# A change to a kernel

A Trainium2 kernel in Tile for eight cores. Each change is traced through the code before it is run; then its result is given, and at the end why.

## The inputs

From the reference program:

~~~python
D_MODEL = 1024
BATCH = 1
SEQ = 1024
DEPTH = 1
DN_HEADS = 8
DN_DK = 128
DN_DV = 128
DN_CONV = 4
DN_CHUNK = 64
DIL_GROUPS = ((128, 1), (512, 4), (2048, 16))
DIL_HEADS = 4
DIL_DH = 128
ATT_BLOCK = 128
NORM_EPS = 1e-6
N_DIL = len(DIL_GROUPS)
DN_QK_W = DN_HEADS * DN_DK
DN_V_W = DN_HEADS * DN_DV
DIL_W = DIL_HEADS * DIL_DH
PROJ_SIZES = (DN_QK_W, DN_QK_W, DN_V_W, DN_V_W, DN_HEADS, DN_HEADS,
              N_DIL * DIL_W, N_DIL * DIL_W, N_DIL * DIL_W, DIL_W, D_MODEL, D_MODEL)
PROJ_W = sum(PROJ_SIZES)
kernel_name = "hybrid_deltanet_dilated_alibi_block"
_drawn_inputs = setup_float32
def setup_float32(seed: int = 0) -> dict:
    key = jax.random.key(0)
    ks = jax.random.split(key, 12)
    f32 = jnp.float32
    x = jax.random.normal(ks[0], (BATCH, SEQ, D_MODEL), f32)
    norm_w = 1.0 + 0.01 * jax.random.normal(ks[1], (DEPTH, D_MODEL), f32)
    w_in = jax.random.normal(ks[2], (DEPTH, D_MODEL, PROJ_W), f32) * D_MODEL ** -0.5
    conv_w = jax.random.normal(ks[3], (DEPTH, DN_CONV, 2 * DN_QK_W + DN_V_W), f32) * DN_CONV ** -0.5
    a_log = jnp.log(jax.random.uniform(ks[4], (DEPTH, DN_HEADS), f32, 1.0, 16.0))
    dt = jnp.exp(jax.random.uniform(ks[5], (DEPTH, DN_HEADS), f32, np.log(1e-3), np.log(1e-1)))
    dt_bias = dt + jnp.log(-jnp.expm1(-dt))
    dn_norm_w = 1.0 + 0.01 * jax.random.normal(ks[6], (DEPTH, DN_DV), f32)
    w_o_dn = jax.random.normal(ks[7], (DEPTH, DN_V_W, D_MODEL), f32) * DN_V_W ** -0.5
    w_o_dil = jax.random.normal(ks[8], (DEPTH, DIL_W, D_MODEL), f32) * DIL_W ** -0.5
    w_out = jax.random.normal(ks[9], (DEPTH, D_MODEL, D_MODEL), f32) * D_MODEL ** -0.5
    final_norm_w = 1.0 + 0.01 * jax.random.normal(ks[10], (D_MODEL,), f32)
    return {"x": x, "norm_w": norm_w, "w_in": w_in, "conv_w": conv_w, "a_log": a_log,
            "dt_bias": dt_bias, "dn_norm_w": dn_norm_w, "w_o_dn": w_o_dn, "w_o_dil": w_o_dil,
            "w_out": w_out, "final_norm_w": final_norm_w}
def setup_float32(seed=0):
    import zlib
    import numpy as np
    out = dict(_drawn_inputs(seed))
    spreads = {}
    factors = {'norm_w': 8.0, 'dn_norm_w': 8.0, 'final_norm_w': 5.84}
    for name, (base, spread) in spreads.items():
        noise = np.random.default_rng([zlib.crc32(name.encode()), seed]).standard_normal(out[name].shape)
        drawn = base * np.exp(spread * noise) if base else spread * noise
        out[name] = __import__('jax').numpy.asarray(drawn.astype(out[name].dtype))
    for name, factor in factors.items():
        out[name] = (out[name] * factor).astype(out[name].dtype)
    return out
def setup_inputs():
    return {k: jnp.asarray(v).astype(jnp.bfloat16) for k, v in setup_float32(0).items()}
~~~

## The kernel

This version passes the check below. Parts that the changes do not touch are left out, as marked.

~~~python
import numpy as np
import concourse.bass as bass
from concourse import mybir
BF = mybir.dt.bfloat16
F32 = mybir.dt.float32
F16 = mybir.dt.float16
ACTF = mybir.ActivationFunctionType
ALU = mybir.AluOpType
AX = mybir.AxisListType
EPS = 1e-6
C_QA, C_KA, C_VA, C_ZA, C_BA = 0, 1024, 2048, 3072, 4096
C_QB, C_KB, C_VB, C_ZB, C_GA, C_GB = 4112, 5648, 7184, 8720, 9232, 10256
LEVELS = (2, 4, 8, 16, 32, 64)
def input_shard_spec():
    return {"x": (None, ("core_a", "core_b", "hbm"), None)}
def _tables():
    import ml_dtypes
    bf = ml_dtypes.bfloat16
    t = np.arange(128)
    ident = np.eye(128, dtype=np.float32)
    minc = (t[:, None] <= t[None, :]).astype(np.float32)
    msx = (t[:, None] > t[None, :]).astype(np.float32)
# ... lines 23 to 28 left out
    for b in (1,) + LEVELS:
        i, j = t[:, None], t[None, :]
        lv.append(((i // (2 * b) == j // (2 * b)) & ((i // b) % 2 == 1) & ((j // b) % 2 == 0)).astype(np.uint16))
    cols = [lv[0]]
    for b, m in zip(LEVELS, lv[1:]):
        odd = np.arange(128).reshape(-1, 2, b)[:, 1].reshape(-1)
        cols.append(np.tile(m.T[:, odd], (1, 4)))
    masks = np.concatenate(cols, axis=1).astype(np.uint16)
    BIG = 1e30
    L = np.arange(128)
    d0 = np.zeros((2, 2, 128, 1152), np.float32)
    for par in range(2):
        base = np.array([2 * a + p for p in (par, 1 - par) for a in range(2)])
        k0 = (base[:, None] + 4 * np.arange(128)[None, :]).reshape(-1)
        k1 = np.concatenate([k0 + 512, (base[:, None] + 4 * np.arange(96, 128)[None, :]).reshape(-1)])
        for a in range(2):
            r = par + 2 * a
            dA = (r + 4 * L)[:, None] - k0[None, :]
            dB = (r + 4 * L + 512)[:, None] - k1[None, :]
            d = np.concatenate([dA, dB], axis=1)
            d0[par, a] = np.where((d >= 0) & (d <= 128), d, BIG)
    def g1(lq, lk):
        d = lq[:, None] - lk[None, :]
        return np.where((d >= 0) & (d <= 128), d, BIG)
    def g2(lq, lk):
        d = lq[:, None] - lk[None, :]
        ok = (d >= 0) & (d % 4 == 0) & (d // 4 <= 128)
        return np.where(ok, d // 4, BIG)
# ... lines 57 to 65 left out
def kernel(tc, ins, outs):
# ... lines 67 to 75 left out
    sl_d = nc.inline_tensor(slopes_np, "c_sl")
    pid = nc.partition_id()
    hd = nc.snap(pid // 2)
    par = nc.snap(pid % 2)
    NL = 1 + len(LEVELS)
    import contextlib
    es = contextlib.ExitStack()
    with es:
        const = es.enter_context(tc.sbuf_pool(name="const", bufs=1))
        big = es.enter_context(tc.sbuf_pool(name="big", bufs=1))
# ... lines 86 to 90 left out
        def PA(shape, dt=F32):
            return psA.tile(shape, dt, name="pa", tag="pa")
        def PB(shape, dt=F32):
            return psB.tile(shape, dt, name="pb", tag="pb")
        def PC(shape, dt=F32):
            return psC.tile(shape, dt, name="pc", tag="pc")
        xs = const.tile([128, 1024], BF, name="xs")
        sq = const.tile([128, 640], BF, name="sq")
        sqf = const.tile([128, 256], F32, name="sqf")
        mk = const.tile([128, 128 + (NL - 1) * 256], mybir.dt.uint16, name="mk")
        nw8 = const.tile([8, 128], BF, name="nw8")
        def load_cols(t, col, ks=slice(0, 8), eng=nc.sync):
            eng.dma_start(out=t, in_=w_in.rearrange("(k p) c -> p k c", p=128)[:, ks, col])
        dnww = big.tile([128, 4, 8, 128], BF, name="dnww", tag="dnw")
        wk_a, wv_a, wq_a, wz_a = (dnww[:, i] for i in range(4))
        wba = const.tile([128, 8, 16], BF, name="wba")
        cw = const.tile([128, 3, 4], BF, name="cw")
        hp = const.tile([128, 2], BF, name="hp")
        dnw = const.tile([128, 1], BF, name="dnw_")
        warm = const.tile([128, 1], F32, name="warm")
        XH = 640
        nc.sync.dma_start(out=xs[:, 0:XH], in_=x[:, 0:XH])
        nc.sync.dma_start(out=xs[:, XH:1024], in_=x[:, XH:1024])
        nc.vector.memset(warm[:], 0.0)
        nc.scalar.activation(warm[:], warm[:], ACTF.Softplus)
        nc.sync.dma_start(out=sq[:, 0:256], in_=sq_d[:, 0:256])
        nc.sync.dma_start(out=nw8[:], in_=ins["norm_w"][0].rearrange("(k p) -> k p", p=128))
        load_cols(wk_a, bass.ds(C_KA + pid * 128, 128))
        load_cols(wv_a[:, 0:4], bass.ds(C_VA + pid * 128, 128), slice(0, 4))
        def load_cw(i):
            nc.sync.dma_start(out=cw[:, i, :], in_=ins["conv_w"][0].rearrange("j c -> c j")[bass.ds(pid * 128 + i * 1024, 128), :])
        load_cw(1)
        attw = big.tile([128, 10, 8, 128], BF, name="attw", tag="attw")
        d0 = const.tile([128, 2, 1152], BF, name="d0")
        d12 = const.tile([128, 768], BF, name="d12")
        slope = const.tile([128, 3], F32, name="slope")
        def loads():
            load_cols(wba[:], slice(C_BA, C_BA + 16))
            nc.sync.dma_start(out=hp[:, 0:1], in_=ins["a_log"][0:1, bass.ds(pid, 1)].to_broadcast([128, 1]))
            nc.sync.dma_start(out=hp[:, 1:2], in_=ins["dt_bias"][0:1, bass.ds(pid, 1)].to_broadcast([128, 1]))
            load_cols(wv_a[:, 4:8], bass.ds(C_VA + pid * 128, 128), slice(4, 8))
            nc.sync.dma_start(out=sq[:, 256:640], in_=sq_d[:, 256:640])
            nc.sync.dma_start(out=sqf[:], in_=sqf_d[:, :])
            load_cw(2)
            load_cw(0)
            nc.sync.dma_start(out=dnw[:], in_=ins["dn_norm_w"].rearrange("o c -> c o"))
            nc.sync.dma_start(out=mk[:], in_=mk_d[:, :])
            load_cols(wq_a, bass.ds(C_QA + pid * 128, 128))
            load_cols(attw[:, 3], bass.ds(C_KB + hd * 128, 128))
            load_cols(attw[:, 6], bass.ds(C_VB + hd * 128, 128))
            load_cols(attw[:, 0], bass.ds(C_QB + hd * 128, 128))
            for g in (1, 2):
                load_cols(attw[:, 3 + g], bass.ds(C_KB + g * 512 + hd * 128, 128))
                load_cols(attw[:, g], bass.ds(C_QB + g * 512 + hd * 128, 128))
            for a in range(2):
                nc.sync.dma_start(out=d0[:, a, :], in_=d0_d[bass.ds(par, 1), a].rearrange("o p f -> (o p) f"))
            nc.sync.dma_start(out=d12[:], in_=d12_d[:, :])
            nc.sync.dma_start(out=slope[:], in_=sl_d[bass.ds(pid, 1)].rearrange("o p f -> (o p) f"))
            for g in (1, 2):
                load_cols(attw[:, 6 + g], bass.ds(C_VB + g * 512 + hd * 128, 128))
            load_cols(attw[:, 9], bass.ds(C_ZB + hd * 128, 128))
            load_cols(wz_a, bass.ds(C_ZA + pid * 128, 128))
        wqb, wkb, wvb, wzb = [attw[:, i] for i in range(3)], [attw[:, 3 + i] for i in range(3)], [attw[:, 6 + i] for i in range(3)], attw[:, 9]
        perm, ident, minc, msx, cmask = (sq[:, i * 128:(i + 1) * 128] for i in range(5))
        mincf, permTf = sqf[:, 0:128], sqf[:, 128:256]
        lvm = [mk[:, 0:128].unsqueeze(1).to_broadcast([128, 4, 128])] + [mk[:, 128 + i * 256:384 + i * 256] for i in range(NL - 1)]
        uk = wk.tile([128, 1032], BF, name="u", tag="u")
        uv = wk.tile([128, 1032], BF, name="u", tag="u")
        nc.gpsimd.memset(uk[:, 0:8], 0.0)
        nc.gpsimd.memset(uv[:, 0:8], 0.0)
        mh = const.tile([128, 16], F32, name="mh")
        nc.gpsimd.memset(mh[:], -0.5)
        wpow = const.tile([128, 1], F32, name="wpow")
        nc.gpsimd.memset(wpow[:], 1.0)
        nc.gpsimd.tensor_tensor(out=wpow[:], in0=wpow[:], in1=mh[:, 0:1], op=ALU.pow)
        ones = const.tile([128, 128], BF, name="ones")
        nc.gpsimd.memset(ones[:], 1.0)
        onesf = const.tile([128, 128], F32, name="onesf")
        nc.gpsimd.memset(onesf[:], 1.0)
        id16 = const.tile([128, 128], F16, name="id16")
        identb = ident.unsqueeze(1).to_broadcast([128, 4, 128])
        Tb = [big.tile([128, 4, 128], BF, name=f"Tb{hf}") for hf in range(2)]
        Qb = [[big.tile([128, 4, 128], BF, name=f"Qb{hf}_{i}") for i in range(NL - 1)] for hf in range(2)]
        def after(inst, prev):
            tc.add_manual_dep(inst.ins, prev.ins.name, mybir.DependencyInfo(mybir.DependencyClass.NoSync, mybir.DependencyReason.DATA), reason="order")
            return inst
        def rsqrt(dst, src, n):
            return nc.gpsimd.tensor_tensor(out=dst, in0=src, in1=mh[:, 0:n], op=ALU.pow)
        me = big.tile([128, 8, 128], F16, name="me")
        hT = big.tile([128, 8, 8, 128], F16, name="hT", tag="hT")
        def hs(k, hf):
            return hT[:, hf * 4:hf * 4 + 4, k, :]
        def v4(p):
            return p[:].rearrange("p (n t) -> p n t", n=4)
        nwf = const.tile([128, 8], F32, name="nwf")
        wz = const.tile([128, 512], BF, name="wz")
        nc.vector.memset(wz[:], 0.0)
        junkA = wk.tile([128, 1024], BF, name="junkA", tag="t2k")
        junkD = wk.tile([128, 1024], BF, name="junkD", tag="t2k")
        ss = const.tile([128, 3], F32, name="ss")
        rs = const.tile([128, 1], F32, name="rs")
        dgn = const.tile([128, 128], F16, name="dgn")
        def turn(j):
            pt = (PB if j % 2 == 0 else PC)([128, 2, 128])
            for k2 in range(2):
                k = 2 * j + k2
                nc.tensor.matmul(pt[:, k2, :], xs[:, k * 128:(k + 1) * 128], dgn[:], start=True, stop=True)
            return pt
        def evac(j, pt):
            if j % 2:
                for k2 in range(2):
                    k = 2 * j + k2
                    nc.scalar.activation(me[:, k, :], pt[:, k2, :], ACTF.Copy, scale=nwf[:, k:k + 1])
            else:
                nc.vector.tensor_tensor(out=me[:, 2 * j:2 * j + 2, :], in0=pt[:], in1=nwf[:, 2 * j:2 * j + 2].unsqueeze(2).to_broadcast([128, 2, 128]), op=ALU.mult)
        def idle(n, cols=512):
            for i in range(n):
                nc.tensor.matmul(pw[:, 0:cols], wz[:, 0:128], wz[:, 0:cols], start=True, stop=True)
        wbas = const.tile([128, 8, 2], BF, name="wbas")
        hpf = const.tile([128, 2], F32, name="hpf")
        ea = const.tile([128, 1], F32, name="ea")
        def conv(u, idx, dve=(), prev=None):
            acc = []
            last_i = None
            for hf in range(2):
                a = wk.tile([128, 512], F32, name="cacc", bufs=4)
                for i in range(4):
                    o = 5 + i + hf * 512
                    w = cwf[:, idx, i:i + 1]
                    if hf in dve:
                        if i == 0:
                            after(nc.vector.tensor_scalar(out=a[:], in0=u[:, o:o + 512], scalar1=w, scalar2=None, op0=ALU.mult), prev)
                        else:
                            nc.vector.scalar_tensor_tensor(out=a[:], in0=u[:, o:o + 512], scalar=w, in1=a[:], op0=ALU.mult, op1=ALU.add)
                        continue
                    m = a if i == 0 else wk.tile([128, 512], F32, name="cm", bufs=1)
                    last_i = nc.gpsimd.tensor_tensor(out=m[:], in0=u[:, o:o + 512], in1=w.to_broadcast([128, 512]), op=ALU.mult)
                    if i:
                        last_i = nc.gpsimd.tensor_tensor(out=a[:], in0=a[:], in1=m[:], op=ALU.add)
                acc.append(a)
            return acc, last_i
        def silu(acc, name, prev):
            s = big.tile([128, 1024], BF, name=f"s_{name}")
            for hf in range(2):
                th = wk.tile([128, 512], BF, name="th")
                after(nc.scalar.activation(th[:], acc[hf][:], ACTF.Tanh), prev[0])
                after(nc.vector.scalar_tensor_tensor(out=s[:, hf * 512:(hf + 1) * 512], in0=th[:], scalar=1.0, in1=acc[hf][:], op0=ALU.add, op1=ALU.mult), prev[1])
            return s
        def sumsq(s):
            s2 = wk.tile([128, 1024], BF, name="s2", tag="hx")
            p = PB([128, 8])
            for n in range(8):
                if n % 4 == 0:
                    nc.scalar.activation(s2[:, n * 128:n * 128 + 512], s[:, n * 128:n * 128 + 512], ACTF.Square)
                nc.tensor.matmul(p[:, n:n + 1], s2[:, n * 128:(n + 1) * 128], ones[:, 0:1], start=True, stop=True)
            return p
        def uview(u, hf):
            return u[:, 8 + hf * 512:520 + hf * 512].rearrange("p (n l c) -> p n l c", n=4, c=4)
        def cview(p):
            return p[:].rearrange("p (n c l) -> p n l c", n=4, c=4)
        kT = big.tile([128, 1024], BF, name="s_k")
        def kconv(hf):
            p = PA([128, 512])
            for i in range(4):
                o = 5 + i + hf * 512
                nc.tensor.matmul(p[:], dg[:, i, :], uk[:, o:o + 512], start=(i == 0), stop=(i == 3))
            return p, wk.tile([128, 512], BF, name="th")
        def ktanh(c):
            nc.scalar.activation(c[1][:], c[0][:], ACTF.Tanh)
        def ksilu(hf, p, th):
            nc.vector.scalar_tensor_tensor(out=kT[:, hf * 512:(hf + 1) * 512], in0=th[:], scalar=1.0, in1=p[:], op0=ALU.add, op1=ALU.mult)
        bap = const.tile([128, 8], F32, name="bap")
        beta = const.tile([128, 8], F32, name="beta")
        sp = const.tile([128, 8], F32, name="sp")
        nea = const.tile([128, 1], F32, name="nea")
        spb = sp[:].unsqueeze(2).to_broadcast([128, 8, 128])
        msg = big.tile([128, 8, 128], BF, name="msg")
        gam = big.tile([128, 8, 128], BF, name="gam")
        s2 = wk.tile([128, 1024], BF, name="s2", tag="hx")
        ssk = const.tile([128, 8], F32, name="ssk")
        cc_ = const.tile([128, 8], F32, name="cc_")
        NN = big.tile([128, 8, 128], BF, name="NN")
        cwf = const.tile([128, 3, 4], F32, name="cwf")
        dg = const.tile([128, 4, 128], BF, name="dg")
        U = [None, None]
        fills = Tb + Qb[0] + Qb[1]
        def fill(n):
            for t_ in fills[:n]:
                nc.vector.tensor_copy(out=t_[:], in_=identb)
            del fills[:n]
        def gamma_mm(hf):
            sl = slice(hf * 4, hf * 4 + 4)
            p = PB([128, 4, 128])
            nc.tensor.matmul(p[:], minc, msg[:, sl, :], start=True, stop=True)
            return p
        def kscale(hf):
            sl = slice(hf * 4, hf * 4 + 4)
            p = PC([128, 4])
            for n in range(4):
                nc.tensor.matmul(p[:, n:n + 1], s2[:, hf * 512 + n * 128:hf * 512 + (n + 1) * 128], ones[:, 0:1], start=True, stop=True)
            nc.vector.tensor_scalar(out=ssk[:, sl], in0=p[:], scalar1=EPS, scalar2=None, op0=ALU.add)
            rk2 = sm.tile([128, 4], F32, name="rk2")
            nc.vector.reciprocal(rk2[:], ssk[:, sl])
            nc.vector.scalar_tensor_tensor(out=cc_[:, sl], in0=rk2[:], scalar=-1.0, in1=beta[:, sl], op0=ALU.mult, op1=ALU.mult)
        def kk(hf):
            p = PC([128, 4, 128])
            for c in range(4):
                ts = slice((hf * 4 + c) * 128, (hf * 4 + c + 1) * 128)
                nc.tensor.matmul(p[:, c, :], kT[:, ts], kT[:, ts], start=True, stop=True)
            return p
        def tbase(hf, p):
            for c in range(4):
                n = hf * 4 + c
                nc.vector.scalar_tensor_tensor(out=NN[:, n, :], in0=p[:, c, :], scalar=cc_[:, n:n + 1], in1=gam[:, n, :], op0=ALU.mult, op1=ALU.mult)
            nc.vector.copy_predicated(out=Tb[hf][:], mask=lvm[0], data=NN[:, hf * 4:hf * 4 + 4, :])
        def ubase(hf):
            p = PB([128, 4, 128], BF)
            for c in range(4):
                nc.tensor.transpose(p[:, c, :], Tb[hf][:, c, :], ident)
            u = big.tile([128, 4, 128], BF, name=f"U{hf}")
            nc.scalar.copy(u[:], p[:])
            U[hf] = u
        def half(ap, b, par_):
            return ap.rearrange("p c (k e b) -> p (c k) e b", e=2, b=b)[:, :, par_, :]
        def halfc(ap, c, b, par_):
            return ap[:, c, :].rearrange("p (k e b) -> p k e b", e=2, b=b)[:, :, par_, :]
        def level(i, hf, part):
# ... lines 318 to 320 left out
            if part == 0:
                p = PB([128, 256])
                for c in range(4):
                    nc.tensor.matmul(p[:, c * 64:(c + 1) * 64].rearrange("p (k b) -> p k b", **sh), NN[:, hf * 4 + c, :], halfc(u, c, b, 1), start=True, stop=True)
                r_ = nc.vector.copy_predicated(out=half(q_[:], b, 1), mask=lvm[i].rearrange("p (k b) -> p k b", b=b), data=p[:].rearrange("p (k b) -> p k b", b=b))
                return r_
            p = PB([128, 256])
            for c in range(4):
                nc.tensor.matmul(p[:, c * 64:(c + 1) * 64].rearrange("p (k b) -> p k b", **sh), t[:, c, :], halfc(q_, c, b, 1), start=True, stop=True)
            tl_a = nc.scalar.copy(half(u[:], b, 1), p[:].rearrange("p (k b) -> p k b", b=b))
            if i < NL - 1:
                p = PB([128, 256])
                for c in range(4):
                    nc.tensor.matmul(p[:, c * 64:(c + 1) * 64].rearrange("p (k b) -> p k b", **sh), q_[:, c, :], halfc(t, c, b, 0), start=True, stop=True)
                if hf:
                    nc.vector.tensor_copy(out=half(t[:], b, 0), in_=p[:].rearrange("p (k b) -> p k b", b=b))
# ... lines 337 to 339 left out
        kb0 = big.tile([128, 2, 2, 256], F16, name="kb0")
        def kbproj(p, ks):
            for k in ks:
                nc.tensor.matmul(p[:], wkb[0][:, k, :], hTp[:, k].rearrange("p a l -> p (a l)"), start=(k == 0), stop=(k == 7))
        def proj(p, w, hf, ks):
            for k in ks:
                nc.tensor.matmul(v4(p), w[:, k, :], hs(k, hf), start=(k == 0), stop=(k == 7))
        hTp = big.tile([128, 8, 2, 256], F16, name="hTp")
        ET = mybir.EngineType
        syn = const.tile([1, 8, 16], BF, name="syn")
        RG = [list(range(8))]
        with tc.manual_schedule(engines={ET.PE, ET.Activation, ET.DVE, ET.Pool, ET.SP}):
            with tc.collective(replica_groups=RG, shared_outs=[hT[:]], sems=4) as cc:
                pw = psA.tile([128, 512], F32, name="pw", tag="pa")
                idle(7)
                nc.scalar.activation(junkA[:, 0:XH], xs[:, 0:XH], ACTF.Square, accum_out=ss[:, 0:1])
                nc.vector.scalar_tensor_tensor(out=junkD[:, XH:1024], in0=xs[:, XH:1024], scalar=1.0, in1=xs[:, XH:1024], op0=ALU.mult, op1=ALU.mult, accum_out=ss[:, 1:2])
                nc.vector.scalar_tensor_tensor(out=ss[:, 2:3], in0=ss[:, 0:1], scalar=1024 * EPS, in1=ss[:, 1:2], op0=ALU.add, op1=ALU.add)
                rsqrt(rs[:], ss[:, 2:3], 1)
                pn = PB([128, 8])
                nc.tensor.matmul(pn[:], nw8[:], ident[0:8, 0:8], start=True, stop=True)
                nc.vector.tensor_scalar(out=dgn[:], in0=perm, scalar1=rs[:], scalar2=None, op0=ALU.mult)
                nc.vector.tensor_scalar(out=nwf[:], in0=pn[:], scalar1=32.0, scalar2=None, op0=ALU.mult)
                idle(1)
                pt = [turn(j) for j in range(4)]
                for j in range(4):
                    evac(j, pt[j])
                idle(8)
                for j in range(4):
                    cc.remote_dma_broadcast_einops(hT[:, :, 2 * j:2 * j + 2, :].rearrange("p r k t -> p r (k t)"), me[:, 2 * j:2 * j + 2, :].rearrange("p k t -> p (k t)"), remote_sem=cc.sems[j], repeat="R p f -> S p R f")
                nc.gpsimd.tensor_copy(out=wba[:, 0, 0:1], in_=rs[:])
                loads()
                nc.gpsimd.tensor_scalar(out=cwf[:, 1, :], in0=cw[:, 1, :], scalar1=0.5, scalar2=None, op0=ALU.mult)
                for i in range(4):
                    nc.gpsimd.tensor_scalar(out=dg[:, i, :], in0=ident, scalar1=cwf[:, 1, i:i + 1], scalar2=None, op0=ALU.mult)
                nc.gpsimd.tensor_copy(out=id16[:], in_=ident)
                for j in range(4):
                    cc.wait_inc(cc.sems[j], 16, acquire=[hT[:, :, 2 * j:2 * j + 2, :]])
            for k in range(8):
                last_htp = nc.gpsimd.tensor_copy(out=hTp[:, k].rearrange("p a (n l) -> p n a l", n=8), in_=hT[:, :, k, :].rearrange("p n (a q l) -> p q n a l", a=2, q=2)[:, bass.ds(par, 1)].rearrange("p q n a l -> p (q n) a l"))
                if k == 5:
                    nc.gpsimd.tensor_copy(out=wbas[:], in_=wba[:].rearrange("p k (s h) -> p k s h", s=2)[:, :, :, bass.ds(pid, 1)].rearrange("p k s o -> p k (s o)"))
            for i in (2, 0):
                nc.gpsimd.tensor_scalar(out=cwf[:, i, :], in0=cw[:, i, :], scalar1=0.5, scalar2=None, op0=ALU.mult)
            nc.gpsimd.tensor_copy(out=syn[:, 0, :], in_=hTp[0:1, 7, 0, 0:16])
            fill(8)
            pk = [PA([128, 512]) for hf in range(2)]
            pv_ = [PC([128, 512]) for hf in range(2)]
            for j in range(2):
                for w, pp in ((wk_a, pk), (wv_a, pv_)):
                    for hf in range(2):
                        proj(pp[hf], w, hf, range(2 * j, 2 * j + 2))
            proj(pk[0], wk_a, 0, range(4, 8))
            proj(pk[1], wk_a, 1, range(4, 6))
            nc.scalar.copy(uview(uk, 0), cview(pk[0]))
            pba = PC([128, 8, 2])
            for n in range(8):
                for k in range(8):
                    nc.tensor.matmul(pba[:, n, :], hT[:, n, k, :], wbas[:, k, :], start=(k == 0), stop=(k == 7))
            nc.vector.tensor_copy(out=hpf[:], in_=hp[:])
            fill(6)
            nc.scalar.activation(sp[:], pba[:, :, 1], ACTF.Softplus, bias=hpf[:, 1:2])
            nc.vector.tensor_copy(out=bap[:], in_=pba[:, :, 0])
            nc.scalar.activation(ea[:], hpf[:, 0:1], ACTF.Exp)
            c0 = kconv(0)
            proj(pk[1], wk_a, 1, range(6, 8))
            pbe = PB([128, 8])
            nc.tensor.matmul(pbe[:], permTf, bap[:], start=True, stop=True)
            for hf in range(2):
                nc.vector.tensor_tensor(out=msg[:, hf * 4:hf * 4 + 4, :], in0=msx.unsqueeze(1).to_broadcast([128, 4, 128]), in1=spb[:, hf * 4:hf * 4 + 4, :], op=ALU.mult)
            nc.vector.tensor_scalar(out=nea[:], in0=ea[:], scalar1=-1.0, scalar2=None, op0=ALU.mult)
            g0 = gamma_mm(0)
            ktanh(c0)
            proj(pv_[0], wv_a, 0, range(4, 8))
            nc.scalar.activation(beta[:], pbe[:], ACTF.Tanh, scale=0.5)
            nc.vector.tensor_copy(out=uview(uk, 1), in_=cview(pk[1]))
            ksilu(0, *c0)
            nc.vector.tensor_scalar(out=beta[:], in0=beta[:], scalar1=0.5, scalar2=0.5, op0=ALU.mult, op1=ALU.add)
            nc.scalar.activation(gam[:, 0:4, :], g0[:], ACTF.Exp, scale=nea[:])
            nc.scalar.activation(s2[:, 0:512], kT[:, 0:512], ACTF.Square)
            kk0 = kk(0)
            c1 = kconv(1)
            kscale(0)
            nc.scalar.copy(uview(uv, 0), cview(pv_[0]))
            g1 = gamma_mm(1)
            proj(pv_[1], wv_a, 1, range(4, 8))
            pq = [PA([128, 512]) for hf in range(2)]
            nc.scalar.activation(gam[:, 4:8, :], g1[:], ACTF.Exp, scale=nea[:])
            ktanh(c1)
            tbase(0, kk0)
            nc.scalar.copy(uview(uv, 1), cview(pv_[1]))
            proj(pq[0], wq_a, 0, range(8))
            ubase(0)
            ksilu(1, *c1)
            nc.scalar.activation(s2[:, 512:1024], kT[:, 512:1024], ACTF.Square)
            uq = wk.tile([128, 1032], BF, name="u", tag="u")
            nc.gpsimd.memset(uq[:, 0:8], 0.0)
            nc.scalar.copy(uview(uq, 0), cview(pq[0]))
            proj(pq[1], wq_a, 1, range(0, 3))
            level(1, 0, 0)
            kk1 = kk(1)
            kscale(1)
            tbase(1, kk1)
            level(1, 0, 1)
            proj(pq[1], wq_a, 1, range(3, 8))
            level(2, 0, 0)
            nc.scalar.copy(uview(uq, 1), cview(pq[1]))
# ... lines 447 to 457 left out
            nc.scalar.copy(kb0[:, 0].rearrange("p a l -> p (a l)"), pkb[:])
        last_t = [None, None]
        done = {(1, 0, 0), (1, 0, 1), (2, 0, 0), (2, 0, 1), (1, 1, 0), (1, 1, 1), (3, 0, 0), (2, 1, 0)}
        for i in range(1, NL):
# ... lines 462 to 465 left out
        hx = big.tile([128, 8, 2, 64], F16, name="hx", tag="zT")
        for o in range(2):
            after(nc.vector.tensor_copy(out=hx[:, :, o, :].rearrange("p k (a l) -> p k a l", a=2), in_=hTp[:, :, :, 96:128]), last)
        vb0 = big.tile([128, 2, 5, 128], BF, name="vb0")
# ... lines 470 to 478 left out
        rk = const.tile([128, 8], F32, name="rk")
        rsqrt(rk[:], ssk[:], 8)
        br = const.tile([128, 8], F32, name="br")
        after(nc.vector.tensor_tensor(out=br[:], in0=beta[:], in1=rk[:], op=ALU.mult), last)
        va, last_v = conv(uv, 2, (1,), last)
        pg = PB([128, 16])
        nc.tensor.matmul(pg[:, 0:8], mincf, sp[:], start=True, stop=True)
        nc.tensor.matmul(pg[:, 8:16], onesf[:], sp[:], start=True, stop=True)
        gcl = const.tile([128, 16], F32, name="gcl")
        nc.vector.tensor_copy(out=gcl[:], in_=pg[:])
        ee = const.tile([128, 24], F32, name="ee")
        nc.scalar.activation(ee[:, 0:16], gcl[:], ACTF.Exp, scale=nea[:])
        gd = const.tile([128, 8], F32, name="gd")
        nc.vector.tensor_tensor(out=gd[:], in0=gcl[:, 8:16], in1=gcl[:, 0:8], op=ALU.subtract)
        nc.scalar.activation(ee[:, 16:24], gd[:], ACTF.Exp, scale=nea[:])
        ce = const.tile([128, 8], F32, name="ce")
        nc.vector.tensor_tensor(out=ce[:], in0=cc_[:], in1=ee[:, 0:8], op=ALU.mult)
        kw = big.tile([128, 8, 128], BF, name="kw")
        kd = big.tile([128, 8, 128], BF, name="kd")
        pk = PB([128, 8, 128], BF)
        for n in range(8):
            nc.tensor.transpose(pk[:, n, :], kT[:, n * 128:(n + 1) * 128], ident)
        nc.vector.tensor_tensor(out=kw[:], in0=pk[:], in1=ce[:].unsqueeze(2).to_broadcast([128, 8, 128]), op=ALU.mult)
        nc.vector.tensor_tensor(out=kd[:], in0=pk[:], in1=ee[:, 16:24].unsqueeze(2).to_broadcast([128, 8, 128]), op=ALU.mult)
        vT = silu(va, "v", last_t)
        vb = big.tile([128, 8, 128], BF, name="vb", tag="msg")
        pv = PB([128, 8, 128], BF)
        for n in range(8):
            nc.tensor.transpose(pv[:, n, :], vT[:, n * 128:(n + 1) * 128], ident)
        nc.vector.tensor_tensor(out=vb[:], in0=pv[:], in1=br[:].unsqueeze(2).to_broadcast([128, 8, 128]), op=ALU.mult)
        wT = big.tile([128, 8, 128], BF, name="wT", tag="gam")
        uu, mx_ = [], []
        last_wn = []
        for hf in range(2):
            wn = big.tile([128, 4, 128], BF, name=f"wn{hf}", tag=f"Qb{hf}_0")
# ... lines 514 to 517 left out
            u_ = big.tile([128, 4, 128], BF, name=f"uu{hf}", tag=f"Qb{hf}_2")
# ... lines 519 to 523 left out
            m_ = big.tile([128, 4, 128], BF, name=f"mx{hf}", tag=f"Qb{hf}_1")
# ... lines 525 to 534 left out
        Sb = [big.tile([128, 4, 128], BF, name=f"Sb{hf}", tag=f"Qb{hf}_3") for hf in range(2)]
        S32 = None
        for n in range(7):
# ... lines 538 to 540 left out
            S32_n = wk.tile([128, 128], F32, name="S32")
# ... lines 542 to 550 left out
        mg = big.tile([128, 8, 128], BF, name="mg")
        last_mg = after(nc.gpsimd.tensor_tensor(out=mg[:], in0=minc.unsqueeze(1).to_broadcast([128, 8, 128]), in1=spb, op=ALU.mult), last_v)
        from concourse.libnrt import PhysicalAddress, get_dma_mask_from_physical, logical_to_physical_core_id
        RG = [list(range(8))]
        with tc.collective(replica_groups=RG, shared_outs=[kb0[:, 1], vb0[:, 1], syn[:]], sems=3) as cc:
            cc.remote_dma_broadcast_einops(syn[:], ones[0:1, 0:16], remote_sem=cc.sems[2], repeat="R p f -> S p R f")
            for arm in tc.SwitchCoreId([mybir.EngineType.Pool], n=128):
# ... lines 558 to 563 left out
                for sem, t in zip(cc.sems, (kb0, vb0)):
                    cc.wait_inc(sem, bin(get_dma_mask_from_physical(to, src)).count("1"), acquire=[t[:, 1]])
            cc.wait_inc(cc.sems[2], 16, acquire=[syn[:]])
        qa, last_q = conv(uq, 0)
        vx = big.tile([128, 128], BF, name="vx")
        for o in range(2):
            nc.gpsimd.tensor_copy(out=vx[64 * o:64 * o + 64, :], in_=vb0[64 * o:64 * o + 64, o, 4, :])
        wg = [big.tile([128, 8, 1024], BF, name="wga", tag="wga"), big.tile([128, 8, 1024], BF, name="wgb", tag="wgb")]
        fnw = const.tile([128, 1024], BF, name="fnw")
# ... lines 573 to 579 left out
        for g_ in range(3):
# ... lines 581 to 583 left out
            t = big.tile([128, 2, 256], F16, name=f"qb{g_}")
# ... lines 585 to 588 left out
            else:
# ... lines 590 to 592 left out
                t = big.tile([128, 2, 256], F16, name=f"kb{g_}")
                nc.scalar.copy(t[:].rearrange("p a l -> p (a l)"), p[:])
            kb.append(t)
        gamT = big.tile([128, 8, 128], BF, name="gamT", tag="NN")
        eg = big.tile([128, 8, 128], BF, name="eg")
# ... lines 598 to 605 left out
        qT = big.tile([128, 1024], BF, name="s_q")
        qdT = big.tile([128, 1024], BF, name="qdT", tag="s_v")
        for hf in range(2):
            sl = slice(hf * 512, hf * 512 + 512)
            th = wk.tile([128, 512], BF, name="thq")
# ... lines 611 to 619 left out
        def scores(a, B):
            q0, q1, q2 = (qb[i][:, a, B * 128:(B + 1) * 128] for i in range(3))
            n0, nk = (512, 128) if B == 0 else (640, 256)
            W = n0 + 2 * nk
            s = wk.tile([128, 1152], F32, name="s")
# ... lines 625 to 636 left out
            nm = sm.tile([128, 1], F32, name="nm")
            nc.vector.tensor_reduce(out=nm[:], in_=s[:, 0:W], axis=AX.X, op=ALU.max, negate=True)
            pr = wk.tile([128, 1152], F16, name="pr", tag="hx")
            den = sm.tile([128, 1], F32, name="den")
            nc.scalar.activation(pr[:, 0:W], s[:, 0:W], ACTF.Exp, bias=nm[:], accum_out=den[:])
            rd = sm.tile([128, 1], F32, name="rd")
            nc.vector.reciprocal(rd[:], den[:])
            return W, n0, nk, pr, rd
        def values():
            for g_ in (1, 2):
# ... lines 647 to 650 left out
                t = big.tile([128, 4, 128], BF, name=f"vb{g_}")
                nc.scalar.copy(out=t[:], in_=p[:])
                vv.append(t)
            zb = big.tile([128, 4, 128], BF, name="zb")
# ... lines 655 to 658 left out
            th = wk.tile([128, 4, 128], BF, name="th")
# ... lines 660 to 662 left out
        obS = big.tile([128, 8, 2, 32], BF, name="obS")
        def attend(a, B, st):
            W, n0, nk, pr, rd = st
            nb = W // 128
            pT = wk.tile([128, 9, 128], F16, name="pT", tag="t2k")
# ... lines 668 to 681 left out
            ob = sm.tile([128, 128], BF, name="ob")
# ... lines 683 to 688 left out
        qe = const.tile([128, 8], F32, name="qe")
        nc.vector.tensor_scalar(out=qe[:], in0=pq2[:], scalar1=EPS, scalar2=EPS * 128, op0=ALU.add, op1=ALU.mult)
        aq = big.tile([128, 8, 128], BF, name="aq")
# ... lines 692 to 702 left out
        zT = big.tile([128, 1024], BF, name="zT")
        for hf in range(2):
            p = PA([128, 512])
            proj(p, wz_a, hf, range(8))
            th = wk.tile([128, 512], BF, name="th")
            nc.scalar.activation(th[:], p[:], ACTF.Tanh, scale=0.5)
            nc.vector.scalar_tensor_tensor(out=zT[:, hf * 512:hf * 512 + 512], in0=th[:], scalar=1.0, in1=p[:], op0=ALU.add, op1=ALU.mult)
        dnwf = const.tile([128, 1], F32, name="dnwf")
        nc.vector.tensor_scalar(out=dnwf[:], in0=dnw[:], scalar1=0.5, scalar2=None, op0=ALU.mult)
        oaT = big.tile([128, 8, 128], BF, name="oaT", tag="eg")
        def outs1(hf):
# ... lines 714 to 718 left out
            vn = big.tile([128, 4, 128], BF, name=f"vn{hf}", tag=f"Qb{hf}_4")
# ... lines 720 to 726 left out
            so = sm.tile([128, 4], F32, name="so")
            for c in range(4):
                junk2 = sm.tile([128, 128], BF, name="junk2")
                nc.scalar.activation(junk2[:], po[:, c, :], ACTF.Square, accum_out=so[:, c:c + 1])
            mo = sm.tile([128, 4], F32, name="mo")
            nc.vector.scalar_tensor_tensor(out=mo[:], in0=so[:], scalar=1.0 / 128, in1=qe[:, sl], op0=ALU.mult, op1=ALU.add)
            ro = sm.tile([128, 4], F32, name="ro")
            rsqrt(ro[:], mo[:], 4)
            return po, ro
        def outs2(hf, po, ro):
            sl = slice(hf * 4, hf * 4 + 4)
            og = wk.tile([128, 4, 128], BF, name="og", tag="th")
            nc.vector.tensor_tensor(out=og[:], in0=po[:], in1=ro[:].unsqueeze(2).to_broadcast([128, 4, 128]), op=ALU.mult)
            pt = PB([128, 4, 128])
            for c in range(4):
                nc.tensor.matmul(pt[:, c, :], og[:, c, :], perm, start=True, stop=True)
            nc.vector.scalar_tensor_tensor(out=oaT[:, sl, :].rearrange("p n t -> p (n t)"), in0=pt[:].rearrange("p n t -> p (n t)"), scalar=dnwf[:],
                                           in1=zT[:, hf * 512:(hf + 1) * 512], op0=ALU.mult, op1=ALU.mult)
# ... lines 745 to 752 left out
        RG = [list(range(8))]
        oaG = big.tile([128, 8, 128], BF, name="oaG", tag="s_k")
        tile_mesh_alltoall_device(tc, oaG[:], oaT[:], replica_groups=RG)
        attend(1, 1, st3)
        obG = big.tile([128, 8, 64], BF, name="obG")
        tile_mesh_alltoall_device(tc, obG[:], obS[:].rearrange("p s a l -> p s (a l)"), replica_groups=RG)
        wod = big.tile([128, 8, 1024], BF, name="wod", tag="attw")
        nc.sync.dma_start(out=wod[:], in_=ins["w_o_dn"][0].rearrange("(k p) c -> p k c", p=128))
        wol = big.tile([128, 4, 1024], BF, name="wol", tag="dnw")
        nc.sync.dma_start(out=wol[:], in_=ins["w_o_dil"][0].rearrange("(k p) c -> p k c", p=128))
        wou = big.tile([128, 8, 1024], BF, name="wou", tag="hT")
        nc.sync.dma_start(out=wou[:], in_=ins["w_out"][0].rearrange("(k p) c -> p k c", p=128))
        tg = big.tile([128, 16, 128], BF, name="tg", tag="tg")
# ... lines 766 to 773 left out
        ev = big.tile([128, 8, 1024], BF, name="ev", tag="wgb")
        for r in range(1, 8):
            nc.gpsimd.memset(ev[:, r, :], 0.0)
        mT = big.tile([128, 8, 128], BF, name="mT", tag="s_q")
        last_b = None
        for q2_ in range(2):
# ... lines 780 to 787 left out
            m2 = wk.tile([128, 4, 128], F32, name="m2", tag="s")
# ... lines 789 to 795 left out
            m1 = wk.tile([128, 4, 128], F32, name="m1", tag="t2k")
            nc.vector.scalar_tensor_tensor(out=m1[:], in0=tg[:, 8 + q2_ * 4:12 + q2_ * 4, :], scalar=1.0, in1=pb_[:], op0=ALU.add, op1=ALU.mult)
            nc.vector.tensor_tensor(out=mT[:, sl, :], in0=m1[:], in1=m2[:], op=ALU.add)
        xr = big.tile([128, 1024], F32, name="xr", tag="tg")
        xf = big.tile([128, 1024], F32, name="xf", tag="hTp")
        ssx = const.tile([128, 4], F32, name="ssx")
        cs = [slice(0, 384), slice(384, 704), slice(704, 896), slice(896, 1024)]
# ... lines 803 to 807 left out
        sx = sm.tile([128, 3], F32, name="sx")
        for q4, c in enumerate(cs):
            last_xr = nc.vector.scalar_tensor_tensor(out=xr[:, c], in0=pw4[q4][:], scalar=0.5, in1=xs[:, c], op0=ALU.mult, op1=ALU.add)
            n = c.stop - c.start
            if q4 == 3:
                junkD = wk.tile([128, 128], BF, name="junk3", tag="th")
                last_xr = after(nc.vector.scalar_tensor_tensor(out=junkD[:], in0=xr[:, c], scalar=1.0 / 1024, in1=xr[:, c], op0=ALU.mult, op1=ALU.mult, accum_out=ssx[:, 3:4]), last_xr)
            else:
                junk = wk.tile([128, 384], BF, name="junk", tag="t2k")
# ... lines 817 to 825 left out
        rx = sm.tile([128, 1], F32, name="rx")
        nc.scalar.activation(sx[:, 2:3], ssx[:, 2:3], ACTF.Sqrt, bias=sx[:, 1:2])
        after(nc.vector.reciprocal(rx[:], sx[:, 2:3]), last_b)
        y = big.tile([128, 1024], BF, name="y")
        YH = 320
# ... lines 831 to 835 left out
        def parts(r):
            if r == 1:
                return zip(halves, (1, 0))
            if r == 7:
                return zip((slice(0, 2 * YH), slice(2 * YH, 1024)), (7, 8))
            return ((slice(0, 1024), r),)
        with tc.collective(replica_groups=RG, shared_outs=[ev[:]], sems=9) as cc:
            for arm in tc.SwitchCoreId([mybir.EngineType.Pool], n=128):
# ... lines 844 to 850 left out
                else:
                    cc.wait_entry_barrier(synchronizes=[ev[:]])
                    for r in range(1, 8):
                        fr = logical_to_physical_core_id(arm.logical + r, arm.node_id_4)
                        for c, sem in parts(r):
                            cc.wait_inc(cc.sems[sem], bin(get_dma_mask_from_physical(fr, to)).count("1"), acquire=[ev[:, r, c]])
        for c in halves:
            nc.sync.dma_start(out=out[0:128, c], in_=y[:, c])
# ... lines 859 to 862 left out
~~~

## The check

Each version is built for the chip and then run in the instruction-level simulator with its race detector on. The run must end, and the outputs must be finite and agree with the reference within bounds. A version can fail by a data race, a semaphore race, a deadlock, NaN or inf, wrong values, a read of memory that it has not written, or a refusal by the build. The simulator fills memory that was never written with NaN and refuses most reads of bytes that still belong to an earlier tile. Tile gives a tile its slot at its first write; tiles of one tag take their slots in the order in which the code first writes them, while other ready work may be reordered; a deadlock over slots is found when the kernel is built.

## Change 1, to the kernel above

~~~diff
--- before.py
+++ after.py
@@ -113,24 +113,24 @@
         nc.sync.dma_start(out=xs[:, XH:1024], in_=x[:, XH:1024])
         nc.vector.memset(warm[:], 0.0)
         nc.scalar.activation(warm[:], warm[:], ACTF.Softplus)
+        load_cols(wba[:], slice(C_BA, C_BA + 16), eng=nc.scalar)
         nc.sync.dma_start(out=sq[:, 0:256], in_=sq_d[:, 0:256])
         nc.sync.dma_start(out=nw8[:], in_=ins["norm_w"][0].rearrange("(k p) -> k p", p=128))
         load_cols(wk_a, bass.ds(C_KA + pid * 128, 128))
         load_cols(wv_a[:, 0:4], bass.ds(C_VA + pid * 128, 128), slice(0, 4))
         def load_cw(i):
             nc.sync.dma_start(out=cw[:, i, :], in_=ins["conv_w"][0].rearrange("j c -> c j")[bass.ds(pid * 128 + i * 1024, 128), :])
-        load_cw(1)
         attw = big.tile([128, 10, 8, 128], BF, name="attw", tag="attw")
         d0 = const.tile([128, 2, 1152], BF, name="d0")
         d12 = const.tile([128, 768], BF, name="d12")
         slope = const.tile([128, 3], F32, name="slope")
         def loads():
-            load_cols(wba[:], slice(C_BA, C_BA + 16))
             nc.sync.dma_start(out=hp[:, 0:1], in_=ins["a_log"][0:1, bass.ds(pid, 1)].to_broadcast([128, 1]))
             nc.sync.dma_start(out=hp[:, 1:2], in_=ins["dt_bias"][0:1, bass.ds(pid, 1)].to_broadcast([128, 1]))
-            load_cols(wv_a[:, 4:8], bass.ds(C_VA + pid * 128, 128), slice(4, 8))
+            load_cw(1)
             nc.sync.dma_start(out=sq[:, 256:640], in_=sq_d[:, 256:640])
             nc.sync.dma_start(out=sqf[:], in_=sqf_d[:, :])
+            load_cols(wv_a[:, 4:8], bass.ds(C_VA + pid * 128, 128), slice(4, 8))
             load_cw(2)
             load_cw(0)
             nc.sync.dma_start(out=dnw[:], in_=ins["dn_norm_w"].rearrange("o c -> c o"))
@@ -176,8 +176,10 @@
             return inst
         def rsqrt(dst, src, n):
             return nc.gpsimd.tensor_tensor(out=dst, in0=src, in1=mh[:, 0:n], op=ALU.pow)
-        me = big.tile([128, 8, 128], F16, name="me")
-        hT = big.tile([128, 8, 8, 128], F16, name="hT", tag="hT")
+        meR = big.tile([128, 1056], F16, name="me")
+        hR = big.tile([128, 8, 1056], F16, name="hT", tag="hT")
+        me = meR[:, 0:1024].rearrange("p (k t) -> p k t", k=8)
+        hT = hR[:, :, 0:1024].rearrange("p r (k t) -> p r k t", k=8)
         def hs(k, hf):
             return hT[:, hf * 4:hf * 4 + 4, k, :]
         def v4(p):
@@ -206,7 +208,6 @@
         def idle(n, cols=512):
             for i in range(n):
                 nc.tensor.matmul(pw[:, 0:cols], wz[:, 0:128], wz[:, 0:cols], start=True, stop=True)
-        wbas = const.tile([128, 8, 2], BF, name="wbas")
         hpf = const.tile([128, 2], F32, name="hpf")
         ea = const.tile([128, 1], F32, name="ea")
         def conv(u, idx, dve=(), prev=None):
@@ -259,7 +260,7 @@
             nc.scalar.activation(c[1][:], c[0][:], ACTF.Tanh)
         def ksilu(hf, p, th):
             nc.vector.scalar_tensor_tensor(out=kT[:, hf * 512:(hf + 1) * 512], in0=th[:], scalar=1.0, in1=p[:], op0=ALU.add, op1=ALU.mult)
-        bap = const.tile([128, 8], F32, name="bap")
+        bap = const.tile([128, 2, 8], F32, name="bap")
         beta = const.tile([128, 8], F32, name="beta")
         sp = const.tile([128, 8], F32, name="sp")
         nea = const.tile([128, 1], F32, name="nea")
@@ -349,7 +350,7 @@
         syn = const.tile([1, 8, 16], BF, name="syn")
         RG = [list(range(8))]
         with tc.manual_schedule(engines={ET.PE, ET.Activation, ET.DVE, ET.Pool, ET.SP}):
-            with tc.collective(replica_groups=RG, shared_outs=[hT[:]], sems=4) as cc:
+            with tc.collective(replica_groups=RG, shared_outs=[hR[:]], sems=4) as cc:
                 pw = psA.tile([128, 512], F32, name="pw", tag="pa")
                 idle(7)
                 nc.scalar.activation(junkA[:, 0:XH], xs[:, 0:XH], ACTF.Square, accum_out=ss[:, 0:1])
@@ -364,55 +365,58 @@
                 pt = [turn(j) for j in range(4)]
                 for j in range(4):
                     evac(j, pt[j])
-                idle(8)
+                idle(2)
+                pba = PB([128, 16])
+                for k in range(8):
+                    nc.tensor.matmul(pba[:], me[:, k, :], wba[:, k, :], start=(k == 0), stop=(k == 7))
+                nc.vector.tensor_copy(out=meR[:, 1024:1056].bitcast(F32), in_=pba[:])
+                idle(6)
+                ends = [256, 512, 768, 1056]
                 for j in range(4):
-                    cc.remote_dma_broadcast_einops(hT[:, :, 2 * j:2 * j + 2, :].rearrange("p r k t -> p r (k t)"), me[:, 2 * j:2 * j + 2, :].rearrange("p k t -> p (k t)"), remote_sem=cc.sems[j], repeat="R p f -> S p R f")
-                nc.gpsimd.tensor_copy(out=wba[:, 0, 0:1], in_=rs[:])
+                    cs = slice(256 * j, ends[j])
+                    cc.remote_dma_broadcast_einops(hR[:, :, cs], meR[:, cs], remote_sem=cc.sems[j], repeat="R p f -> S p R f")
+                nc.gpsimd.tensor_copy(out=hp[:, 0:1], in_=rs[:])
                 loads()
-                nc.gpsimd.tensor_scalar(out=cwf[:, 1, :], in0=cw[:, 1, :], scalar1=0.5, scalar2=None, op0=ALU.mult)
-                for i in range(4):
-                    nc.gpsimd.tensor_scalar(out=dg[:, i, :], in0=ident, scalar1=cwf[:, 1, i:i + 1], scalar2=None, op0=ALU.mult)
                 nc.gpsimd.tensor_copy(out=id16[:], in_=ident)
                 for j in range(4):
-                    cc.wait_inc(cc.sems[j], 16, acquire=[hT[:, :, 2 * j:2 * j + 2, :]])
+                    cc.wait_inc(cc.sems[j], 16, acquire=[hR[:, :, 256 * j:ends[j]]])
             for k in range(8):
                 last_htp = nc.gpsimd.tensor_copy(out=hTp[:, k].rearrange("p a (n l) -> p n a l", n=8), in_=hT[:, :, k, :].rearrange("p n (a q l) -> p q n a l", a=2, q=2)[:, bass.ds(par, 1)].rearrange("p q n a l -> p (q n) a l"))
                 if k == 5:
-                    nc.gpsimd.tensor_copy(out=wbas[:], in_=wba[:].rearrange("p k (s h) -> p k s h", s=2)[:, :, :, bass.ds(pid, 1)].rearrange("p k s o -> p k (s o)"))
+                    for i in range(2):
+                        nc.gpsimd.tensor_copy(out=bap[:, i], in_=hR[:, :, 1024:1056].bitcast(F32)[:, :, bass.ds(pid + 8 * i, 1)].rearrange("p r o -> p (r o)"))
             for i in (2, 0):
                 nc.gpsimd.tensor_scalar(out=cwf[:, i, :], in0=cw[:, i, :], scalar1=0.5, scalar2=None, op0=ALU.mult)
             nc.gpsimd.tensor_copy(out=syn[:, 0, :], in_=hTp[0:1, 7, 0, 0:16])
-            fill(8)
+            fill(14)
+            nc.vector.tensor_copy(out=hpf[:], in_=hp[:])
+            nc.vector.tensor_scalar(out=cwf[:, 1, :], in0=cw[:, 1, :], scalar1=0.5, scalar2=None, op0=ALU.mult)
+            for i in range(4):
+                nc.vector.tensor_scalar(out=dg[:, i, :], in0=ident, scalar1=cwf[:, 1, i:i + 1], scalar2=None, op0=ALU.mult)
             pk = [PA([128, 512]) for hf in range(2)]
             pv_ = [PC([128, 512]) for hf in range(2)]
             for j in range(2):
                 for w, pp in ((wk_a, pk), (wv_a, pv_)):
                     for hf in range(2):
                         proj(pp[hf], w, hf, range(2 * j, 2 * j + 2))
-            proj(pk[0], wk_a, 0, range(4, 8))
+            proj(pk[0], wk_a, 0, range(4, 6))
             proj(pk[1], wk_a, 1, range(4, 6))
+            proj(pk[0], wk_a, 0, range(6, 8))
+            proj(pk[1], wk_a, 1, range(6, 8))
+            nc.scalar.activation(sp[:], bap[:, 1], ACTF.Softplus, bias=hpf[:, 1:2])
+            nc.scalar.activation(ea[:], hpf[:, 0:1], ACTF.Exp)
             nc.scalar.copy(uview(uk, 0), cview(pk[0]))
-            pba = PC([128, 8, 2])
-            for n in range(8):
-                for k in range(8):
-                    nc.tensor.matmul(pba[:, n, :], hT[:, n, k, :], wbas[:, k, :], start=(k == 0), stop=(k == 7))
-            nc.vector.tensor_copy(out=hpf[:], in_=hp[:])
-            fill(6)
-            nc.scalar.activation(sp[:], pba[:, :, 1], ACTF.Softplus, bias=hpf[:, 1:2])
-            nc.vector.tensor_copy(out=bap[:], in_=pba[:, :, 0])
-            nc.scalar.activation(ea[:], hpf[:, 0:1], ACTF.Exp)
-            c0 = kconv(0)
-            proj(pk[1], wk_a, 1, range(6, 8))
             pbe = PB([128, 8])
-            nc.tensor.matmul(pbe[:], permTf, bap[:], start=True, stop=True)
+            nc.tensor.matmul(pbe[:], permTf, bap[:, 0], start=True, stop=True)
             for hf in range(2):
                 nc.vector.tensor_tensor(out=msg[:, hf * 4:hf * 4 + 4, :], in0=msx.unsqueeze(1).to_broadcast([128, 4, 128]), in1=spb[:, hf * 4:hf * 4 + 4, :], op=ALU.mult)
             nc.vector.tensor_scalar(out=nea[:], in0=ea[:], scalar1=-1.0, scalar2=None, op0=ALU.mult)
             g0 = gamma_mm(0)
-            ktanh(c0)
+            c0 = kconv(0)
             proj(pv_[0], wv_a, 0, range(4, 8))
             nc.scalar.activation(beta[:], pbe[:], ACTF.Tanh, scale=0.5)
             nc.vector.tensor_copy(out=uview(uk, 1), in_=cview(pk[1]))
+            ktanh(c0)
             ksilu(0, *c0)
             nc.vector.tensor_scalar(out=beta[:], in0=beta[:], scalar1=0.5, scalar2=0.5, op0=ALU.mult, op1=ALU.add)
             nc.scalar.activation(gam[:, 0:4, :], g0[:], ACTF.Exp, scale=nea[:])
~~~

### Trace

1. Diff in order.
- `wba` is loaded by `eng=nc.scalar` before the `sq` load; `load_cw(1)` and `wv_a[:, 4:8]` move within `loads()`.
- `me`/`hT` become views of `meR` [128,1056] and `hR` [128,8,1056], F16; tag `hT` grows.
- `wbas` goes; `bap` becomes [128,2,8].
- `shared_outs` names `hR`.
- `pba` becomes a PB tile [128,16] computed from `me`, copied as F32 into `meR[:, 1024:1056]`; the broadcasts carry columns 0:256, 256:512, 512:768, 768:1056; the waits acquire the same ranges.
- The dummy Pool write goes to `hp[:, 0:1]`; `cwf[:,1]` and `dg` move from Pool to DVE.
- Pool extracts `bap` after k=5.
- `fill(14)` replaces 8+6; `proj`, Softplus, `kconv(0)`, `ktanh` are reordered.

2. Load of `wba`. `load_cols` now uses its `eng` argument, and a plain copy from the ACT queue is legal HWDGE. The destination [128,8,16] matches `w_in` columns 4096:4112. The only other former writer, `tensor_copy(out=wba[:, 0, 0:1])`, is gone, so `wba[:, 0, 0]` holds weights. The PE read in the `pba` loop is a tracked read after that DMA.

3. The gate on `loads()`. Pool writes `hp[:, 0:1]` from `rs`, and the first SP transfer in `loads()` now writes those same bytes, a tracked write after write. SP issues the rest behind it. Does the dummy survive in `hp`? The `a_log` DMA overwrites column 0 and the next overwrites column 1; `hpf` reads `hp[:]` after both. The dummy follows the four broadcasts on Pool, none of which needs a byte loaded in `loads()`. No cycle arises.

4. The view `me`. `meR[:, 0:1024]` split at k=8 gives 128 per k, so me[:,0] is 0:128, me[:,3] 384:512, me[:,7] 896:1024. `evac` writes j=0 to 0:256 (DVE), j=1 to 256:512 (ACT), j=3 to 768:1024 (ACT). `hT` has row step 1056 for r and 128 for k. `hs` keeps its [128,4,128] shape with step 1056. In the `hTp` copy the merge `(q n)` has q of count 1, so the new n step does no harm.

5. `pba`. For k=0..7, `me[:, k, :]` is stationary (128 features by 128 permuted tokens), `wba[:, k, :]` moving (16 columns); the result is [128 tokens,16], one group, start at k=0, stop at k=7. F16 stationary beside BF moving is the pairing that the removed lines used with `hT` and `wbas`. Is a bank shared? PB tiles so far are `pn`, turn 0, turn 2; `nwf` has read `pn` and the DVE evacuations have read the turns before this point in the written order. So a slot can free even with a small psB, whose count is left out. `pw` stays another tile in psA, and the idle matmuls on either side never touch `pba`.

6. The bitcast write. 32 F16 elements are 64 bytes, 16 F32: equal to `pba` [128,16]. Byte offset 2048 is a multiple of 4. DVE takes one PSUM input and writes SBUF, legal. Broadcast j=3 reads `meR[:, 768:1056]`, which overlaps this write and ACT's evac of 768:1024, so it waits for both through tile tracking. Each broadcast's source width equals its destination width: 256, 256, 256, 288.

7. F32 bits carried as F16: about one low half in 32 has an all-ones F16 exponent, which read as F16 would be NaN or inf. Does any instruction compute on them as F16? Arithmetic reads of `hT` cover only 0:1024; the tail is read only by Pool under `.bitcast(F32)`. The broadcast has F16 on both sides, hence no cast. Whether the transfer applies a finite test by dtype is not in the code, and the Trainium skill does not say; some risk remains.

8. Waits. `wait_inc(cc.sems[j], 16, ...)` keeps four semaphores and count 16. Acquired columns for j=0 are 0:256, for j=3 768:1056; together all of `hR`. The tail read after k=5 comes after all four waits on Pool. All eight ranks write their r slot, so nothing in `hR` is unwritten.

9. Extraction. `hR[:, :, 1024:1056].bitcast(F32)` is [128,8,16]; row step 2112 bytes is 528 F32. Index `pid + 8*i` runs 0..7 and 8..15, inside 16. `wba` was formerly split `(s h)` with s=2, so column pid is s=0 and pid+8 is s=1: `bap[:,0]` equals the old beta projection and `bap[:,1]` the old decay one. Row n is rank n, as in `hT[:, n, k, :]`; tokens are permuted alike, and `permTf` is still applied to `bap[:, 0]`. Softplus reads [128,8] into `sp` [128,8]. Pool only moves SBUF bytes within a partition.

10. DVE's new work. `fills` holds 2+6+6=14 tiles; `fill(14)` empties it, and no later printed line needs more. Then `hpf`, `cwf[:,1]`, four `dg` writes, all before `kconv(0)` in code. `cwf[:,1]` reads `cw[:,1]`, loaded in `loads()`; `ident` is in the early `sq` 0:256. As the same-engine read hazard in the Trainium skill (VectorE: DVE Perf Modes) warns, `dg` reading the fresh `cwf` scalar needs a semaphore; the tile dependency on `cwf` supplies it. `cwf[:,2]` and `[:,0]` on Pool are disjoint.

11. Reordered stretch, as a cycle question. PE finishes pk[0] 4:6, pk[1] 4:6, then 6:8 of each; separate one-bank groups, start only at k=0. ACT: Softplus (needs `bap` from Pool, `hpf` from DVE), Exp, copy of pk[0]. PE: pbe, g0 (needs `msg` on DVE, which needs `sp`), then `kconv(0)` (needs `uk` and `dg`). ACT then does beta's Tanh and `ktanh(c0)`; DVE copies pk[1] before `ksilu(0)`. Every arrow runs backwards in the written order.

12. Slots in that stretch. If psA had two slots, `c0` would take pk[0]'s after its ACT copy, which precedes. pC loses the old `pba`, so its pressure falls. PB still has pbe then g0. `kconv(0)` reads `uk` 5..519: the memset 0:8 and the first copy 8:520 cover it.

13. Space and leftovers. Growth is roughly 64+512 bytes plus `bap`, less `wbas`; the full total cannot be formed since pools are left out. `wou` (16384 bytes) fits tag `hT`, now 16896. Left-out `level` lines are not judged. `cs` is rebound to a list later, before its next use.

14. Weighing: no printed line yields an ordering, shape or value fault. The riskiest access is the F32 tail of `hR`, closed by the acquire 768:1056 at j=3 and the matching bitcast read. Doubt remains over a finite test on the F16-typed transfer and over space. The forecast is that it passes.

Verdict before the run: it passes the check (chance of passing: 79 in 100).

### Result

The version produced NaN or inf.

~~~text
concourse.bass_interp.WorkerFailure: Worker process crashed during simulation: 3 (exit code 1), 4 (exit code 1), 6 (exit code 1), 8 (exit code 1)
Worker 3 raised bass_rust.NonfiniteError: me_206 has 50 nan elements, 0.13563368055555555%
(The other workers' errors are in this exception's `raised`, and on stderr.)
~~~

## Trying a fix

Step 7 names it. The message's 0.13563368% makes 50 NaN elements 50 of 36864, and 128 × 288 is 36864: the j=3 source `meR[:, 768:1056]`, read as F16 over F32 bits. A repair must carry the tail in its own type; finite F16 pairs also stay finite as F32.

~~~diff
--- before.py
+++ after.py
@@ -375,5 +375,5 @@
                 for j in range(4):
                     cs = slice(256 * j, ends[j])
-                    cc.remote_dma_broadcast_einops(hR[:, :, cs], meR[:, cs], remote_sem=cc.sems[j], repeat="R p f -> S p R f")
+                    cc.remote_dma_broadcast_einops(hR[:, :, cs].bitcast(F32), meR[:, cs].bitcast(F32), remote_sem=cc.sems[j], repeat="R p f -> S p R f")
                 nc.gpsimd.tensor_copy(out=hp[:, 0:1], in_=rs[:])
                 loads()
~~~

Both ends become F32, so no cast arises, and the widths are 128, 128, 128 and 144 words at even F16 offsets. An F32 NaN or inf would need an all-ones F16 exponent in its high half, which finite activations lack. Bytes, semaphores and counts stay. The risk is that the collective refuses a bitcast operand of `shared_outs=[hR[:]]`, or that an ordering fault was hidden; both weigh less than the cure. Chance of passing: 80 in 100.

The patched version passed the check.

The run confirms that the source read as F32 passes the finite test; the patched version was not run on a chip. The bytes sent are unchanged, so it quiets the check, and a NaN in a low F16 half would now pass the send unseen. "A repair must carry the tail in its own type" is too strong: finite F16 columns would serve too. Broadcasts 0 to 2, without a tail, were not tested alone.

## Why change 1 failed

The check reads the source of a broadcast with `repeat=` in the type of its access pattern and requires finite values; that rule is read from the message together with the patched run, which sends the same bytes as F32 and passes. Before the change only F16 activations crossed, since `pba` was computed after the exchange from `hT` and `wbas`.

On a chip nothing objects to the failing version: source and destination are both F16, so the copy casts nothing, and the tail's reader restores F32. Not run.

The trace in hindsight. Step 7 stood on the fault and let it go. It computed "about one low half in 32" and left "whether the transfer applies a finite test by dtype" as a residual risk, and step 14 forecast a pass. The check's own text fails a version on NaN or inf, and does not limit that to the outputs. Multiplying 1/32 by the 128 × 16 = 2048 low halves gives about 64 bad patterns per core, which makes the event near certain once such a test exists. Step 14 also names the wrong access: the read that failed is the F16 read of the source `meR[:, 768:1056]`, not a read of the tail of `hR`.

Step 8 also errs in resting the tail read on "after all four waits on Pool". By default `cc.wait_inc` executes nothing. The tail read is held because it overlaps the acquire of 768:1056 at j=3. The conclusion there stands. Step 1 says that `load_cw(1)` moves within `loads()`; it moves into `loads()` from before it, and this has no part in the failure.

To carry over. When a change carries packed F32 bits in an F16 tile, look for every access, a DMA or broadcast source included, that reads those columns without the bitcast, and count how many halves would be NaN or inf patterns under the checker's finite test.
